# A change to a kernel

A Trainium2 kernel in raw Bass. Each change is traced through the code before it is run; then its result is given, and at the end why.

## The inputs

From the reference program:

~~~python
D_MODEL = 1024
BATCH = 1
SEQ = 1024
DEPTH = 2
DEC_BATCH = 1
DEC_SEQ = 32
PAST_LEN = 1024
CHUNK = 64
Q_BLOCK = 128
HEAD_DIM = 64
FOX_HEADS = 6
FOX_W = FOX_HEADS * HEAD_DIM
SWA_HEADS = 6
SWA_KV_HEADS = 2
SWA_GROUP = SWA_HEADS // SWA_KV_HEADS
SWA_W = SWA_HEADS * HEAD_DIM
SWA_KV_W = SWA_KV_HEADS * HEAD_DIM
WINDOW = 128
WINDOW_CHUNKS = WINDOW // CHUNK
MLA_HEADS = 4
MLA_Q_LORA = 256
MLA_KV_LORA = 128
MLA_NOPE = 64
MLA_ROPE = 32
MLA_V = 64
MLA_QK = MLA_NOPE + MLA_ROPE
MLA_W = MLA_HEADS * MLA_V
ROPE_BASE = 10000.0
MIX_W = FOX_W + SWA_W + MLA_W
D_FF = 2816
CONV_W = 3
EPS = 1e-6
NEG_INF = -1e30
IN_SIZES = (FOX_W, FOX_W, FOX_W, FOX_HEADS, SWA_W, SWA_KV_W, SWA_KV_W, MLA_Q_LORA, MLA_KV_LORA, MLA_ROPE)
IN_W = sum(IN_SIZES)
IN_CUTS = tuple(int(c) for c in np.cumsum(IN_SIZES)[:-1])
kernel_name = 'hybrid_fox_swa_mla_convffn_stream_step'
~~~

The reference program's inputs, by name, type and shape:

~~~text
x_prompt: float32 [1, 1024, 1024]
x_sample: float32 [1, 32, 1024]
cache_fox_k: float32 [2, 1, 1024, 6, 64]
cache_fox_v: float32 [2, 1, 1024, 6, 64]
cache_fox_logf: float32 [2, 1, 1024, 6]
cache_swa_k: float32 [2, 1, 128, 2, 64]
cache_swa_v: float32 [2, 1, 128, 2, 64]
cache_mla_ckv: float32 [2, 1, 1024, 128]
cache_mla_krope: float32 [2, 1, 1024, 32]
state_ffn_conv: float32 [2, 1, 2, 2816]
g_norm1: float32 [2, 1024]
w_in: float32 [2, 1024, 2214]
b_fox_f: float32 [2, 6]
g_fox_q: float32 [2, 64]
g_fox_k: float32 [2, 64]
g_swa_q: float32 [2, 64]
g_swa_k: float32 [2, 64]
swa_sinks: float32 [2, 6]
g_mla_cq: float32 [2, 256]
g_mla_ckv: float32 [2, 128]
w_mla_uq: float32 [2, 256, 384]
w_mla_ukv: float32 [2, 128, 512]
g_mla_q: float32 [2, 96]
g_mla_k: float32 [2, 96]
g_mix_out: float32 [2, 1024]
w_out: float32 [2, 1024, 1024]
g_norm2: float32 [2, 1024]
w_ffn_up: float32 [2, 1024, 5632]
w_ffn_conv: float32 [2, 3, 2816]
b_ffn_conv: float32 [2, 2816]
w_ffn_down: float32 [2, 2816, 1024]
~~~

## The kernel

This version passes the check below. Parts that the changes do not touch are left out, as marked.

~~~python
import math
from contextlib import ExitStack, contextmanager
import numpy as np
import concourse.bass as bass
from concourse import mybir
F32 = mybir.dt.float32
F32R = mybir.dt.float32r
ACT = mybir.ActivationFunctionType
ALU = mybir.AluOpType
AX = mybir.AxisListType.X
P = 128
D = 1024
# ... lines 13 to 15 left out
DEPTH = 2
# ... lines 17 to 19 left out
TT = QT + 1
# ... lines 21 to 28 left out
DFF = 2816
FC = DFF // P
CW = 3
# ... lines 32 to 36 left out
IN_W = 2214
WN = 246
WSTEPS = IN_W // WN
V_G1, V_G2, V_GM, V_CW, V_CB, V_ST = 0, 8, 16, 24, 24 + CW * FC, 24 + (CW + 1) * FC
V_N = V_ST + 2 * FC
# ... lines 42 to 45 left out
class Steps:
    def __init__(self, eng, sem, base=0):
        self.eng, self.sem, self.base, self.n = eng, sem, base, 0
# ... lines 49 to 52 left out
    def wait(self, n):
        self.eng.wait_ge(self.sem, self.base + n)
    def after(self, ins):
        self.wait(self.mark(ins))
def is_first(i):
    return isinstance(i, int) and i == 0
# ... lines 59 to 62 left out
C_ID, C_TRI, C_ONE, C_MFOX, C_MMLA, C_COS = 0, 128, 256, 384, 512, 640
# ... lines 64 to 103 left out
class Places:
# ... lines 105 to 110 left out
    WHI, WLO = 83776, 83776 + 24576
    SLOT = 8192
# ... lines 113 to 116 left out
    def at(self, name, shape, offset, dt=F32):
        return self.nc.alloc_sbuf_tensor_at(name, shape, dt, offset=self.base + offset, align_bytes=8)
FEATS = lambda k, l: [(V_G1, k.g_norm1[l].rearrange("(c p) -> c p", p=P)),
# ... lines 120 to 123 left out
class Rows:
    def __init__(self, k, lay):
        self.k, self.lay = k, lay
        sem = k.sems["vec"]
# ... lines 128 to 131 left out
    def load(self, sp):
        k, lay = self.k, self.lay
        for at, src in self.free:
            sp.dma_start(k.row[:, at:at + src.shape[1]], src[lay].partition_broadcast(P)).then_inc(self.rows_in, 16)
# ... lines 136 to 138 left out
        for at, n, d in ((R_FQ, HD, HD), (R_SQ, HD, HD), (R_MQ, MQK, MQK)):
            last = dve.tensor_scalar(row[:, at:at + n], row[:, at:at + n], float(d) ** -0.5, None, ALU.mult)
        last.then_inc(self.scaled, 1)
        dve.wait_ge(self.scaled, 1)
        mq = row[:, R_MQ:R_MQ + MQK]
        dve.tensor_tensor(mq, mq, row[:, R_MK:R_MK + MQK], ALU.mult).then_inc(self.scaled, 1)
class Load:
    def __init__(self, nc, k, places, bank):
        self.k, self.bank = k, bank
        sem = k.sems["tok"]
        (self.const_in, self.feats_in, self.vec_turned, self.vec_ready, self.tile_moved, self.turned, self.staged,
         self.gained, self.hi_done, self.lo_done, self.summed, self.rooted, self.inverted,
         self.cleared) = (sem[n] for n in ("const", "feat", "vt", "vr", "x", "t", "st", "g", "hi", "lo", "ss", "rt",
                                           "iv", "clr"))
        row = places.ROW_OF_PROJ
        self.xin = [places.at(f"xin{t}", [P, D], t * row) for t in range(TT)]
        self.stage = [places.at(f"xst{t}", [P, DC, P if t < QT else DEC], t * row + 4 * D) for t in range(TT)]
        self.vst = places.at("vstage", [P, 4, P], QT * row + 5120)
        self.gx = places.at("gained", [P, DC, TOK], places.LO)
        self.sqx = places.at("sqx", [P, D], places.WLO + places.SLOT)
        self.hi, self.lo = k.hi, k.lo
# ... lines 160 to 173 stand in the diff
        sp.dma_start(self.xin[t][0:n, :], src).then_inc(self.tile_moved[t], 16)
    def store(self, sp):
        for t in range(TT):
            n = self.rows(t)
            sp.wait_ge(self.staged, t + 1)
            sp.dma_start(self.k.x_dram[:, :, t * P:t * P + n], self.stage[t][:, :, :])\
                .then_inc(self.tile_moved[t], 16)
# ... lines 181 to 195 stand in the diff
        if t >= 2:
            pe.wait_ge(self.gained, t - 1)
            pe.wait_ge(self.staged, t - 1)
        for c in range(DC):
            last = pe.transpose(self.tile(t)[:, c, :], self.xin[t][0:n, c * P:(c + 1) * P], ident[0:n, 0:n])
        last.then_inc(self.turned, 1)
    def scalar_first(self, act):
        k = self.k
        act.wait_ge(self.const_in, 16)
# ... lines 205 to 216 stand in the diff
        else:
# ... lines 218 to 226 stand in the diff
    def vector_first(self, dve):
        dve.memset(self.k.rs1[:, :], 1.0).then_inc(self.cleared, 1)
        dve.wait_ge(self.vec_ready, 1)
    def vector(self, dve, t):
        n, k = self.rows(t), self.k
        at = slice(t * P, t * P + n)
# ... lines 233 to 248 stand in the diff
    def scale_ready(self, act, t):
        act.wait_ge(self.inverted, t + 1)
        act.wait_ge(self.tile_moved[t], 32)
def norm(nc, k, xT, hi, lo, vec, gain, tag, groups, also):
    with ExitStack() as s:
        G, HC = len(groups), DC // 2
        T = lambda n, shape: s.enter_context(nc.sbuf_tensor(n + tag, shape, F32))
        sq, hf, rs = T("nsq", [P, 2, DC, TN]), T("nhf", [P, 2, DC, TN]), T("nrs", [P, 2, G, TN])
        ps = s.enter_context(nc.psum_tensor("nps" + tag, [P, 2, G, 512], F32))
        sem = k.sems["norm"]
        squared, pool_squared, summed, logged, inverted, normed, hi_done, low, pool_low = (sem[n] for n in
                                                         ("sq", "ps", "sum", "ln", "rs", "hf", "hi", "lo", "lp"))
        ones = k.const[:, C_ONE:C_ONE + P]
        group_of = [g for g, (a, b) in enumerate(groups) for c in range(a, b)]
        cols = lambda t: slice(t * TN, (t + 1) * TN)
        half = lambda h: slice(h * HC, (h + 1) * HC)
        shared = HC + HC // 2
        with nc.Block() as block:
# ... lines 267 to 270 left out
            def _(act):
                def square(t):
                    if t >= 2:
                        act.wait_ge(summed, t - 1)
                    act.activation(sq[:, t % 2, half(0)], xT[:, half(0), cols(t)], ACT.Square).then_inc(squared, 1)
                def inverse_root(t):
# ... lines 277 to 279 left out
                    for g, (a, b) in enumerate(groups):
                        act.activation(rs[:, t % 2, g, :], ps[:, t % 2, g, 0:TN], ACT.Ln, scale=1.0 / (P * (b - a)),
                                       bias=k.const[:, C_EPS:C_EPS + 1]).then_inc(logged, 1)
# ... lines 283 to 287 left out
                for t in range(NT):
# ... lines 289 to 292 left out
                    for h in range(2):
                        act.wait_ge(normed, DC * t + HC * (h + 1))
                        act.activation(hi[:, half(h), cols(t)], hf[:, t % 2, half(h)], ACT.Copy).then_inc(hi_done, 1)
# ... lines 296 to 308 left out
            def _(dve):
                def low_half(t):
                    dve.wait_ge(hi_done, 2 * t + 1)
                    dve.tensor_tensor(lo[:, half(0), cols(t)], hf[:, t % 2, half(0)],
                                      hi[:, half(0), cols(t)].bitcast(F32), ALU.subtract).then_inc(low, 1)
                for t in range(NT):
                    dve.wait_ge(inverted, t + 1)
                    if t >= 2:
                        dve.wait_ge(low, t - 1)
# ... lines 318 to 325 left out
                dve.wait_ge(hi_done, 2 * NT)
# ... lines 327 to 329 left out
            def _(pool):
# ... lines 331 to 338 left out
                for t in range(NT):
                    pool.wait_ge(hi_done, 2 * t + 2)
# ... lines 341 to 343 left out
                    pool.tensor_tensor(lo[:, own, cols(t)], hf[:, t % 2, own],
                                       hi[:, own, cols(t)].bitcast(F32), ALU.subtract).then_inc(pool_low, 1)
# ... lines 346 to 351 left out
class ProjectIn:
    NB = 3
    def __init__(self, nc, k, lay, places, bank, proj, beside, rows):
        self.k, self.lay, self.bank, self.proj, self.beside, self.rows = k, lay, bank, proj, beside, rows
        S = places.SLOT
# ... lines 357 to 359 left out
        self.wlo = [places.at(f"wlo{tag}{b}", [P, DC, WN], places.WLO + b * S, F32R) for b in range(2)]
        sem = k.sems["win"]
        self.raw_in, self.hi_done, self.lo_done, self.tile_done, self.tile_free = (
            sem[n] for n in ("raw", "hi", "lo", "done", "tf"))
        self.per = TT // self.NB
    def steps(self, eng, body, first=0):
        for b in range(first, 2):
            body(0, b, b)
        with eng.Fori(1, WSTEPS // 2) as i:
            for b in range(2):
                body(i, b, 2 * i + b)
        body(WSTEPS // 2, 0, WSTEPS - 1)
    def columns_ready(self, eng, upto):
        for b in range(self.NB):
            eng.wait_ge(self.tile_free[b], self.per * w_in_steps(upto))
    def load_first(self, sp, b):
        sp.dma_start(self.raw[b][:, :, :], w_in_block(self.k, self.lay, b)).then_inc(self.raw_in[b], 16)
    def load(self, sp):
        def body(i, b, step):
            if is_first(i):
                return
            sp.wait_ge(self.lo_done[b], i)
            sp.dma_start(self.raw[b][:, :, :], w_in_block(self.k, self.lay, step)).then_inc(self.raw_in[b], 16)
        self.steps(sp, body)
        self.beside.load_store(sp, self.columns_ready)
    def low(self, pool, i, b):
        pool.wait_ge(self.hi_done[b], i + 1)
        if not (is_first(i) and b == 0):
            pool.wait_ge(self.lo_done[1 - b], i + b)
        pool.tensor_tensor(self.wlo[b][:, :, :], self.raw[b][:, :, :], self.whi[b][:, :, :].bitcast(F32), ALU.subtract)\
            .then_inc(self.lo_done[b], 1)
    def pool(self, pool, first):
        self.steps(pool, lambda i, b, step: self.low(pool, i, b), first)
    def split(self, act, step):
        i, b = divmod(step, 2)
        act.wait_ge(self.raw_in[b], 16 * i + 16)
        act.activation(self.whi[b][:, :, :], self.raw[b][:, :, :], ACT.Copy).then_inc(self.hi_done[b], 1)
# ... lines 397 to 413 stand in the diff
                self.beside.scalar_fox(act)
# ... lines 415 to 420 stand in the diff
                if is_first(step):
                    front.tensor_tile(pe, t)
                if not (is_first(step) and t < NB):
                    pe.wait_ge(self.tile_free[t % NB], step * per + t // NB)
                at = slice(t * P, t * P + n)
                for c in range(DC):
                    for m, (a, w) in enumerate(((k.hi, self.whi), (k.hi, self.wlo), (k.lo, self.whi))):
                        last = pe.matmul(bank[0:n, t % NB, 0:WN], a[:, c, at], w[b][:, c, :],
                                         start=(c == 0 and m == 0), stop=(c == DC - 1 and m == 2))
# ... lines 430 to 436 stand in the diff
        if t == 0:
# ... lines 438 to 449 stand in the diff
        prep.use(bank[:, 3:5, :])
        rows, ld = Rows(k, 0), Load(nc, k, places, bank)
        pin = ProjectIn(nc, k, 0, places, bank, proj, prep, rows)
        front = FrontOfFirst(ld)
        with nc.Block() as block:
# ... lines 455 to 477 stand in the diff
                ld.vector_first(dve)
                for t in range(TT):
                    ld.vector(dve, t)
                    if t:
                        ld.vector_root(dve, t - 1)
                ld.vector_root(dve, TT - 1)
                rows.scale(dve)
                dve.wait_ge(ld.tile_moved[QT], 32)
                prep.vector(dve, pin.columns_ready)
# ... lines 487 to 497 stand in the diff
        self.summed, self.rooted, self.inverted = sem["sum"], sem["rt"], sem["iv"]
# ... lines 499 to 507 stand in the diff
                n = P if i < QT else DEC
                last = pe.matmul(self.bank[0:n, 5, 2 * i:2 * i + 1], tail.acc[:, i * P:i * P + n], ones,
                                 start=True, stop=True)
            last.then_inc(self.summed, 1)
    def scalar_tile(self, act, t):
        if t:
            return
        k, eps = self.k, self.k.const[:, C_EPS:C_EPS + 1]
        act.wait_ge(self.summed, 1)
        sums = self.bank[:, 5, 0:2 * TT].rearrange("p (t two) -> p t two", two=2)
        act.activation(k.rs1[:, 0:QT], sums[:, 0:QT, 0], ACT.Sqrt, scale=1.0 / D, bias=eps)
        act.activation(k.rs1[0:DEC, QT:TT], sums[0:DEC, QT:TT, 0], ACT.Sqrt, scale=1.0 / D, bias=eps[0:DEC])\
            .then_inc(self.rooted, 1)
# ... lines 521 to 527 left out
class Prepare:
# ... lines 529 to 537 left out
    def __init__(self, nc, k, lay, places, proj):
        self.k, self.lay, self.proj = k, lay, proj
        small = [places.SMALL]
        def T(n, shape):
            at = small[0]
            small[0] = at + 4 * math.prod(shape[1:])
# ... lines 544 to 551 left out
        self.turn = T("fturn", [P, 2, TT, ROPE // 2])
        sem = k.sems["fox"]
        self.cached, self.stored, self.act_steps, self.dve_steps = (sem[n] for n in ("cl", "st", "act", "dve"))
# ... lines 555 to 559 left out
    def load_store(self, sp, columns_ready):
# ... lines 561 to 563 left out
        def out(dst, src):
            sp.dma_start(dst, src).then_inc(self.stored, 16)
# ... lines 566 to 571 left out
        for dst, dst_s, src in ((k.mla_ckv_p, k.mla_ckv_s, self.ckv), (k.mla_krope_p, k.mla_krope_s, self.kr)):
# ... lines 573 to 595 left out
        own.after(act.activation(e, ax, ACT.Exp, scale=-1.0))
# ... lines 597 to 662 left out
        for at, row in ((FOXH, R_FK), (0, R_FQ)):
# ... lines 664 to 667 left out
class SwaHeads:
    def __init__(self, nc, k, lay, s, proj):
        NH = SWAH + SWAKV
        self.k, self.lay, self.proj = k, lay, proj
        self.sq = s.enter_context(nc.sbuf_tensor("ssq" + k.tag, [P, TT, NH, HD], F32))
        self.ss = s.enter_context(nc.sbuf_tensor("sss" + k.tag, [P, TT, NH], F32))
        self.heads = proj[:, :, O_SQ:O_SV].rearrange("p t (h d) -> p t h d", d=HD)
        sem = k.sems["swa"]
        self.pool_steps, self.summed, self.inverse_steps, self.stored = (sem[n] for n in ("p", "sum", "inv", "st"))
    def store(self, sp):
        k, lay = self.k, self.lay
        sp.wait_ge(self.pool_steps, 3)
        for dst, src in ((k.swa_k_s[lay, 0, WIN - DEC:WIN], self.proj[0:DEC, QT, O_SK:O_SV]),
                         (k.swa_k_p[lay, 0], self.proj[:, QT - 1, O_SK:O_SV])):
            sp.dma_start(dst.rearrange("t h d -> t (h d)"), src).then_inc(self.stored, 16)
        sp.wait_ge(self.stored, 32)
    def pool(self, pool):
        own = Steps(pool, self.pool_steps)
        own.after(pool.tensor_tensor(self.sq[:, :, :, :], self.heads, self.heads, ALU.mult))
        pool.wait_ge(self.inverse_steps, 2)
        for a, n, row in ((SWAH, SWAKV, R_SK), (0, SWAH, R_SQ)):
            v = self.heads[:, :, a:a + n]
            own.after(pool.tensor_tensor(v, v, bcast(self.ss[:, :, a:a + n], [P, TT, n, HD], 3), ALU.mult))
            own.after(pool.tensor_tensor(v, v, bcast(self.k.row[:, row:row + HD], [P, TT, n, HD], 1, 1), ALU.mult))
    def vector(self, dve):
        dve.wait_ge(self.pool_steps, 1)
        dve.tensor_reduce(self.ss[:, :, :], self.sq[:, :, :, :], AX, ALU.add).then_inc(self.summed, 1)
# ... lines 695 to 700 left out
def fox_rows(nc, k, prep, frow):
    with ExitStack() as s:
        ps = s.enter_context(nc.psum_tensor("fps" + k.tag, [P, 2, 512], F32))
        psF = s.enter_context(nc.psum_tensor("fpsF" + k.tag, [P, QT, P], F32))
        sem = k.sems["fox"]
# ... lines 706 to 736 left out
def attend_prompt(nc, k, kind, heads, kdim, q_of, k_of, v_of, kv_of, yT, yc, frow=None, alibi=None):
# ... lines 738 to 750 left out
    NU = len(units)
    sink = 1 if swa else 0
    with own_semaphores(nc, "att", "clr ld x xh xl s m e n t tl th o y d iv pn dc", [("row", 2)]) as sem, \
            ExitStack() as s:
        T = lambda n, shape, dt=F32: s.enter_context(nc.sbuf_tensor(n + kind + k.tag, shape, dt))
        qT = [T("qT" + n, [96, RQ, 2, P], F32R) for n in ("hi", "lo")]
        kT = [T("kT" + n, [96, 2, 2, SEQ], F32R) for n in ("hi", "lo")]
        NPR = 3
        pr = T("pr", [P, NPR, 2, 512])
        pT = T("pT", [P, 2, 2, 2 if swa else QT, P])
        st = T("st", [P, 3, NU, 2])
# ... lines 762 to 764 left out
        psS = s.enter_context(nc.psum_tensor("psS" + kind + k.tag, [P, 2, 2, 512], F32))
        psX = s.enter_context(nc.psum_tensor("psX" + kind + k.tag, [P, 2, 2, P], F32))
        psT = s.enter_context(nc.psum_tensor("psT" + kind + k.tag, [P, 8, P], F32))
        psO = s.enter_context(nc.psum_tensor("psO" + kind + k.tag, [P, 512], F32))
        (cleared, loaded, row_in, x_done, x_hi, x_lo, scored, maxed, expd, normed, turned, t_low, t_high, mixed,
         y_done, dve_steps, inverted, pool_normed, dve_cleared) = (sem[n] for n in ("clr", "ld", "row", "x", "xh", "xl", "s", "m", "e", "n", "t", "tl",
                                                "th", "o", "y", "d", "iv", "pn", "dc"))
        ident = k.const[:, C_ID:C_ID + P]
# ... lines 773 to 783 left out
        with nc.Block() as block:
# ... lines 785 to 892 left out
            def _(act):
# ... lines 894 to 901 left out
                for m in range(NU + 3):
# ... lines 903 to 912 left out
                    if m < NU:
# ... lines 914 to 918 left out
                        for n, e in enumerate(es):
                            src, dst = psS[:, m % 2], pr[:, m % NPR]
                            if len(es) == 2:
                                src, dst = src[:, n, :], dst[:, n, :]
                            else:
                                src, dst = (v.rearrange("p e n -> p (e n)") for v in (src, dst))
# ... lines 925 to 989 left out
def attend_sample(nc, k, kind, heads, q_new, kunits, kdim, row_of, tiles, loads, yT, yc, fs=None, beside=None):
# ... lines 991 to 995 left out
    G = (heads + 3) // 4
# ... lines 997 to 1003 left out
    with own_semaphores(nc, "smp", "z qt qd x k s d m e n t o y", [("in", 3), ("xo", 2), ("to", 2)]) as sem, \
            ExitStack() as s:
        T = lambda n, shape: s.enter_context(nc.sbuf_tensor(n + "_s" + kind + k.tag, shape, F32))
# ... lines 1007 to 1010 left out
        st = T("st", [P, 4, G])
# ... lines 1012 to 1015 left out
        psS = s.enter_context(nc.psum_tensor("psS_s" + kind + k.tag, [P, NPC, 512], F32))
        psX = s.enter_context(nc.psum_tensor("psX_s" + kind + k.tag, [P, 2, 4, P], F32))
# ... lines 1018 to 1022 left out
        ident = k.const[:, C_ID:C_ID + P]
        engines = (nc.scalar, nc.vector)
        def unload(eng, b):
            for j in range(b, J, 2):
# ... lines 1027 to 1032 left out
                for m, (i, cnt) in enumerate(parts):
                    o = offs[ts[i]]
                    if cnt:
                        src = psX[0:n, b, i:i + cnt, :].rearrange("p t n -> p (t n)")
                        ww = cnt * P
                    else:
                        ww = tiles[ts[i]][0]
                        src = psX[0:n, b, i, 0:ww]
# ... lines 1041 to 1063 left out
        with nc.Block() as block:
# ... lines 1065 to 1081 left out
            def _(pe):
# ... lines 1083 to 1086 left out
                for j, (u, ts) in enumerate(jobs):
# ... lines 1088 to 1092 left out
                    for n, t in enumerate(ts):
                        r = tiles[t][0]
                        src = fs[0:r, t, :] if u == "f" else tiles[t][1](u)
# ... lines 1096 to 1219 left out
def mla_prepare(nc, k, lay, proj, qm, km, vm):
    KT = 2 * QT + 1
    ORDER = [*range(QT), 2 * QT, *range(QT, 2 * QT)]
    half = ROPE // 2
    NS = 4
    with ExitStack() as s:
        T = lambda n, shape: s.enter_context(nc.sbuf_tensor("m" + n + k.tag, shape, F32))
# ... lines 1227 to 1232 left out
        psX = s.enter_context(nc.psum_tensor("mpsX" + k.tag, [P, 2, 512], F32))
# ... lines 1234 to 1239 left out
        ident = k.const[:, C_ID:C_ID + P]
# ... lines 1241 to 1247 left out
        with nc.Block() as block:
# ... lines 1249 to 1348 left out
            def _(pe):
                def turn(m):
                    n, t = latents(ORDER[m])
                    if m >= 2:
                        pe.wait_ge(x_out, m - 1)
                    for c in range(3):
                        if t is None and c < 2:
                            continue
                        src = (ckc[:, ORDER[m] - QT, :] if t is None else
                               (cq[0:n, t, c * P:(c + 1) * P] if c < 2 else ckv[0:n, t, :]))
                        last = pe.transpose(psX[:, m % 2, c * P:c * P + n], src, ident[0:n, 0:n])
                    last.then_inc(turned, 1)
# ... lines 1361 to 1382 left out
class ProjectOut:
    O = DC * NT
    def __init__(self, nc, k, lay, places, bank, raw, whi, wlo):
        self.k, self.lay, self.bank, self.raw = k, lay, bank, raw
        self.whi, self.wlo = whi[:, 2:4], wlo[:, 2:4]
        S, tag = places.SLOT, f"_{lay}"
# ... lines 1389 to 1421 left out
    def low(self, pool, m):
        b = m % 2
        pool.wait_ge(self.hi_w[b], m // 2 + 1)
        if m:
            pool.wait_ge(self.lo_w[1 - b], (m + 1) // 2)
        pool.tensor_tensor(self.wlo[:, b], self.raw[:, b], self.whi[:, b].bitcast(F32), ALU.subtract)\
            .then_inc(self.lo_w[b], 1)
# ... lines 1429 to 1453 left out
    def pool(self, pool, next_low):
        for m in range(DC):
            if m + 1 < DC:
                self.low(pool, m + 1)
            for t in range(NT):
                o = m * NT + t
                pool.wait_ge(self.squared, o + 1)
                acc, sq = self.rsb[:, self.cols(o)], self.sq[:, o % 2, :]
                if m == 0:
                    pool.tensor_copy(acc, sq).then_inc(self.squares_added, 1)
                else:
                    pool.wait_ge(self.squares_added, o - NT + 1)
                    pool.tensor_tensor(acc, acc, sq, ALU.add).then_inc(self.squares_added, 1)
            if m >= DC - 2:
                next_low(pool, m - DC + 2)
# ... lines 1469 to 1487 left out
        bank = self.bank
# ... lines 1489 to 1508 left out
class ConvFFN:
    PAIRS = FC // 2
    EXT = CW - 1
    RW = TOK + 2 * EXT
    CL = RW - EXT
    SB = SEQ + EXT
    A0, B0, D0, D1, A1, B1 = range(6)
    REST = SEQ - 2 * TN
    def __init__(self, nc, k, lay, places, bank, raw, whi, wlo, pout):
        self.k, self.lay, self.bank, self.raw, self.whi, self.wlo, self.pout = k, lay, bank, raw, whi, wlo, pout
# ... lines 1519 to 1527 left out
        sem = k.sems["ffn"]
# ... lines 1529 to 1534 left out
        vec = k.vec[lay]
        self.vec = vec
        self.vcw = vec[:, V_CW:V_CB].rearrange("p (w c) -> p w c", c=FC)
        self.vst = vec[:, V_ST:V_N].rearrange("p (t c) -> p t c", c=FC)
# ... lines 1539 to 1544 left out
    def load_first(self, sp, b):
        sp.dma_start(self.raw[:, b], up_block(self.k, self.lay, b * DFF)).then_inc(self.raw_in[b], 16)
# ... lines 1547 to 1552 left out
    def load(self, sp):
        def body(g, roles, n0):
            for o, r in enumerate(roles):
                if is_first(g) and o < 2:
                    continue
                if r in (self.D0, self.D1):
                    src = self.down[bass.ds(2 * (g - 1) + (r - self.D0), 1)].rearrange("j p m n -> p (j m) n")
                else:
                    col = (2 * g + (r >= self.A1)) * P + (DFF if r in (self.B0, self.B1) else 0)
                    src = up_block(self.k, self.lay, col)
# ... lines 1563 to 1576 left out
    def low(self, pool, n, o, r):
        if not is_first(n):
            pool.wait_ge(self.split, n)
        pool.wait_ge(self.hi_done, n + 1)
        pool.tensor_tensor(self.wlo[:, r], self.raw[:, o % 2], self.whi[:, r].bitcast(F32), ALU.subtract)\
            .then_inc(self.split, 1)
# ... lines 1583 to 1589 left out
    def pool(self, pool):
        A0, B0, D0, D1, A1, B1 = range(6)
        def body(g, n0, last=False):
            zero = is_first(g)
            if not zero:
                self.low(pool, n0 + 2, 0, D0)
                self.low(pool, n0 + 3, 1, D1)
            self.scale(pool, g, 0)
            at = n0 + (2 if zero else 4)
            self.low(pool, at, 0, A1)
            self.low(pool, at + 1, 1, B1)
            if not last:
                self.low(pool, at + 2, 0, A0)
                self.low(pool, at + 3, 1, B0)
            self.scale(pool, g, 1)
            if last:
                self.low(pool, at + 2, 0, D0)
                self.low(pool, at + 3, 1, D1)
        body(0, 0)
        with pool.Fori(1, self.PAIRS - 1) as g:
            body(g, self.before(g))
        body(self.PAIRS - 1, self.before(self.PAIRS - 1), last=True)
    def tensor(self, pe, behind):
        k, whi, wlo, bank, pout = self.k, self.whi, self.wlo, self.bank, self.pout
# ... lines 1614 to 1631 left out
        def up_chunk(g, e, n):
# ... lines 1633 to 1636 left out
            pe.wait_ge(self.split, n + 2)
# ... lines 1638 to 1650 left out
        with pe.Fori(1, self.PAIRS) as g:
            n0 = self.before(g)
            up_chunk(g, 0, n0)
            pe.wait_ge(self.split, n0 + 4)
# ... lines 1655 to 1660 left out
        pe.wait_ge(self.row_done, FC)
        pe.wait_ge(self.b_out, 6 * g)
        pe.transpose(bank[0:2 * self.EXT * FC, 5, 0:P], self.tail[:, :, :].rearrange("p t c -> p (t c)"),
                     k.const[:, C_ID:C_ID + P]).then_inc(self.t_done, 1)
        pe.wait_ge(self.split, self.before(g) + 2)
# ... lines 1666 to 1670 left out
    def high_first(self, act, b):
        act.wait_ge(self.raw_in[b], 16)
        act.activation(self.whi[:, (self.A0, self.B0)[b]], self.raw[:, b], ACT.Copy).then_inc(self.hi_done, 1)
    def scalar(self, act):
        A0, B0, D0, D1, A1, B1 = range(6)
        EXT, RW, SB, CL, PAIRS, ax, cb, uhi = self.EXT, self.RW, self.SB, self.CL, self.PAIRS, self.ax, self.cb, self.uhi
        act.wait_ge(self.cleared, 2)
        def high_weights(g, roles, o):
            peeled = isinstance(g, int)
            for r in roles:
# ... lines 1681 to 1691 left out
                act.activation(self.whi[:, r], self.raw[:, o % 2], ACT.Copy).then_inc(self.hi_done, 1)
                o += 1
        def rows_of(g, e):
# ... lines 1695 to 1697 left out
            act.activation(ax[:, e, SB:SB + EXT], self.vst[:, :, bass.ds(ch, 1)].rearrange("p t c -> p (t c)"),
                           ACT.Copy).then_inc(self.state_in, 1)
            act.wait_ge(self.a_out, 6 * g + (3 * e + NT))
            tl_v = lambda a: self.tail[:, a:a + EXT, bass.ds(ch, 1)].rearrange("p t c -> p (t c)")
            act.activation(tl_v(0), ax[:, e, SEQ:SEQ + EXT], ACT.Copy)
            act.activation(tl_v(EXT), ax[:, e, RW - EXT:RW], ACT.Copy).then_inc(self.row_done, 1)
            act.wait_ge(self.conv_done, 2 * g + (e + 1))
            act.activation(cb[:, e, :], cb[:, e, :], ACT.Gelu_apprx_tanh).then_inc(self.gelu_done, 1)
        def high_of(g, e):
# ... lines 1707 to 1710 left out
            act.activation(uhi[:, e, SEQ:TOK], cb[:, e, SB:CL], ACT.Copy).then_inc(self.u_hi, 1)
        def body(g, last=False):
# ... lines 1713 to 1729 left out
        act.activation(self.tl[:, :], self.bank[0:2 * EXT * FC, 5, 0:P], ACT.Copy).then_inc(self.t_out, 1)
    def vector(self, dve, behind):
        EXT, SB, CL, RW, REST, ax, cb, bank, rsb = (self.EXT, self.SB, self.CL, self.RW, self.REST, self.ax, self.cb,
                                                    self.bank, self.rsb)
# ... lines 1734 to 1738 left out
        def rows_of(g, e):
# ... lines 1740 to 1743 left out
            for t in range(NT):
                dve.wait_ge(self.a_done, 6 * g + (3 * e + t + 1))
                if t < NT - 1:
                    dve.tensor_tensor(ax[:, e, EXT + t * TN:EXT + (t + 1) * TN], bank[:, t, 0:TN],
                                      rsb[:, self.cols(t)], ALU.mult).then_inc(self.a_out, 1)
                else:
                    dve.tensor_tensor(ax[:, e, EXT + t * TN:EXT + SEQ], bank[:, t, 0:REST], rsb[:, t * TN:SEQ],
                                      ALU.mult)
                    dve.tensor_tensor(ax[:, e, SB + EXT:RW], bank[:, t, REST:TN], rsb[:, SEQ:TOK], ALU.mult)\
                       .then_inc(self.a_out, 1)
        def conv_of(g, e):
            ch = 2 * g + e
            own = Steps(dve, self.conv_steps, 4 * g + 2 * e)
            dve.wait_ge(self.a_out, 6 * g + (3 * e + NT))
# ... lines 1758 to 1778 left out
        def low_of(g, e):
# ... lines 1780 to 1783 left out
            dve.tensor_tensor(self.ulo[:, e, SEQ:TOK], cb[:, e, SB:CL], self.uhi[:, e, SEQ:TOK].bitcast(F32),
                              ALU.subtract).then_inc(self.u_lo, 1)
# ... lines 1786 to 1811 left out
class Tail:
    O = DC * NT
    def __init__(self, k, lay, ffn):
        self.k, self.ffn, self.gain = k, ffn, k.vec[lay + 1][:, V_G1:V_G1 + DC]
        self.acc, self.sq = ffn.pout.rsb, ffn.pout.sq
        sem = k.sems["next"]
        self.hi_done, self.lo_done, self.squared, self.squares_added, self.x_stored = (
            sem[n] for n in ("hi", "lo", "sq", "acc", "st"))
# ... lines 1820 to 1828 left out
    def scalar(self, act):
        for o in range(self.O):
# ... lines 1831 to 1833 left out
            act.activation(self.k.hi[:, m, at], x, ACT.Copy, scale=self.gain[:, m:m + 1]).then_inc(self.hi_done, 1)
            if o >= 2:
                act.wait_ge(self.squares_added, o - 1)
            act.activation(self.sq[:, o % 2, :], x, ACT.Square).then_inc(self.squared, 1)
    def low_part(self, dve, o):
        m, at = self.place(o)
        dve.wait_ge(self.hi_done, o + 1)
        dve.scalar_tensor_tensor(self.k.lo[:, m, at], self.ffn.xT[:, m, at], self.gain[:, m:m + 1],
                                 self.k.hi[:, m, at].bitcast(F32), ALU.mult, ALU.subtract).then_inc(self.lo_done, 1)
# ... lines 1843 to 1847 left out
    def pool(self, pool):
        for o in range(self.O):
            m, at = self.place(o)
            pool.wait_ge(self.squared, o + 1)
            acc, sq = self.acc[:, at], self.sq[:, o % 2, :]
            if m == 0:
                pool.tensor_copy(acc, sq).then_inc(self.squares_added, 1)
            else:
                pool.wait_ge(self.squares_added, o)
                pool.tensor_tensor(acc, acc, sq, ALU.add).then_inc(self.squares_added, 1)
class StoreTokens:
    NB = 3
    def __init__(self, nc, k, lay, places, bank, ffn):
        self.k, self.bank, self.ffn = k, bank, ffn
        self.xout = [places.at(f"xout{b}", [P, D], places.WHI + o) for b, o in enumerate((0, 4096, 16384))]
        sem = k.sems["out"]
# ... lines 1864 to 1869 left out
    def turn(self, pe, t):
        n, ident = self.rows(t), self.k.const[:, C_ID:C_ID + P]
        upto = DC * (1 + (t * P + n - 1) // TN)
        self.ffn.added(pe, upto - 2)
        self.ffn.added(pe, upto - 1)
        if t == 0:
            pe.wait_ge(self.ffn.t_out, 1)
        if t >= self.NB:
            pe.wait_ge(self.copied, t - self.NB + 1)
        for c in range(DC):
            last = pe.transpose(self.tile(t)[:, c * P:(c + 1) * P], self.ffn.xT[:, c, t * P:t * P + n], ident)
        last.then_inc(self.turned, 1)
# ... lines 1882 to 1884 left out
    def scalar(self, act):
        for t in range(TT):
# ... lines 1887 to 1889 left out
            act.activation(self.xout[t % self.NB][0:self.rows(t), :], self.tile(t), ACT.Copy).then_inc(self.copied, 1)
# ... lines 1891 to 1899 left out
def layer_out(nc, k, lay, places, y_hi, y_lo, raw, proj, prep):
    last = lay == DEPTH - 1
    with nc.psum_tensor(f"bank_b{lay}", [P, 8, 512], F32) as bank:
# ... lines 1903 to 1905 left out
        ffn = ConvFFN(nc, k, lay, places, bank, raw, whi, wlo, pout)
        if last:
            out = StoreTokens(nc, k, lay, places, bank, ffn)
        else:
            prep.use(bank[:, 3:5, :])
            rows, tail = Rows(k, lay + 1), Tail(k, lay, ffn)
            pin, front = ProjectIn(nc, k, lay + 1, places, bank, proj, prep, rows), FrontOfNext(k, bank, tail, ffn)
        with nc.Block() as block:
            @block.sync
            def _(sp):
# ... lines 1916 to 1924 left out
                else:
                    sp.wait_ge(ffn.b_done, 6 * ffn.PAIRS)
# ... lines 1927 to 1953 left out
            def _(dve):
# ... lines 1955 to 1957 left out
                else:
                    ffn.vector(dve, lambda o: tail.vector(dve, o))
                    front.vector(dve)
# ... lines 1961 to 1963 left out
                    prep.vector(dve, pin.columns_ready)
            @block.gpsimd
            def _(pool):
                pout.low(pool, 0)
                pout.pool(pool, ffn.low_first)
                ffn.pool(pool)
                if not last:
                    pin.low(pool, 0, 0)
                    tail.pool(pool)
                    pin.pool(pool, 1)
def restart(nc, sems):
    with nc.Block() as block:
        @block.gpsimd
        def _(pool):
            for x in sems:
                pool.sem_clear(x)
@contextmanager
def own_semaphores(nc, name, singles, several=()):
    with ExitStack() as s:
        one = lambda n: s.enter_context(nc.semaphore(f"{name}_{n}"))
        sem = {n: one(n) for n in singles.split()}
        for n, m in several:
            sem[n] = [one(f"{n}{i}") for i in range(m)]
        yield sem
        restart(nc, [x for v in sem.values() for x in (v if isinstance(v, list) else [v])])
def program(nc, k):
# ... lines 1990 to 1997 stand in the diff
        d = one(name, singles)
        for n, m in several:
            d[n] = many(f"{name}_{n}", m)
        for v in d.values():
            layer.extend(v if isinstance(v, list) else [v])
        k.sems[name] = d
    group("vec", "r d")
    group("norm", "sq ps sum ln rs hf hi lo lp")
    group("win", "", [("raw", 2), ("hi", 2), ("lo", 2), ("done", 3), ("tf", 3)])
    group("next", "sum rt iv hi lo sq acc st")
    group("fox", "cl st act dve f fc ft rh")
    group("swa", "p sum inv st")
    group("mla", "w c dve t xo q k qo ko ksq ksum qsum z inv")
    group("wout", "xh xl sq acc sum ln rs xa", [("raw", 2), ("hi", 2), ("lo", 2), ("x", 2), ("done", 2), ("add", 2),
                                              ("xo", 2)])
    group("ffn", "clr hi split a ao row cs conv gelu b bo uh ul t to st si sc", [("raw", 2), ("p", 2), ("po", 2)])
    with ExitStack() as s:
        T = lambda n, shape, dt=F32: s.enter_context(nc.sbuf_tensor(n, shape, dt))
        k.const = T("const", [P, C_N])
        k.identr, k.mfoxr, k.mmlar = (T(n, [P, P], F32R) for n in ("identr", "mfoxr", "mmlar"))
        k.vec, k.row, k.rs1 = [T(f"vec{l}", [P, V_N]) for l in range(DEPTH)], T("row", [P, R_N]), T("rs1", [P, TT + 1])
        places = Places(nc, nc.sbuf_base)
        k.hi = places.at("x_hi", [P, DC, TOK], places.HI, F32R)
        k.lo = places.at("x_lo", [P, DC, TOK], places.LO, F32R)
        proj = places.at("proj", [P, TT, IN_W], places.PROJ)
        prep = [Prepare(nc, k, l, places, proj) for l in range(DEPTH)]
        first_layer_in(nc, k, places, proj, prep[0])
        for lay in range(DEPTH):
            k.tag = f"_{lay}"
            y_hi, y_lo, raw = mixers(nc, k, lay, places, proj, prep[lay], layer)
            layer_out(nc, k, lay, places, y_hi, y_lo, raw, proj, prep[min(lay + 1, DEPTH - 1)])
def mixers(nc, k, lay, places, proj, prep, used):
    left, right = ExitStack(), ExitStack()
    def rt(n, shape, dt=F32, where=right):
        return where.enter_context(nc.sbuf_tensor(n + k.tag, shape, dt, side="right"))
    def keep(stack, n, size):
        stack.enter_context(nc.sbuf_tensor(n + k.tag, [P, size // 4], F32))
# ... lines 2035 to 2085 left out
    def first_blocks(sp):
        for b in range(2):
            sp.dma_start(raw[:, b], w_out_block(k, lay, b)).then_inc(k.sems["wout"]["raw"][b], 16)
# ... lines 2089 to 2117 left out
    for name, shape in _OUTS:
# ... lines 2119 to 2124 left out
~~~

## The check

Each version is built for the chip and then run in the instruction-level simulator with its race detector on. The run must end, and the outputs must be finite and agree with the reference within bounds. A version can fail by a data race, a semaphore race, a deadlock, NaN or inf, wrong values, a read of memory that it has not written, or a refusal by the build. The simulator fills memory that was never written with NaN and refuses most reads of bytes that still belong to an earlier tile.

## Change 1, to the kernel above

~~~diff
--- before.py
+++ after.py
@@ -160,14 +160,13 @@
         self.rest = V_N - P
     def rows(self, t):
         return P if t < QT else DEC
-    def vectors(self, sp):
+    def vectors(self, sp, l):
         k, split = self.k, P - V_ST
-        for l in range(DEPTH):
-            for at, src in FEATS(k, l):
-                sp.dma_start(self.vst[at:at + src.shape[0], 2 * l, :], src).then_inc(self.feats_in, 16)
-            state = k.state_ffn_conv[l, 0].rearrange("t (c p) -> (t c) p", p=P)
-            sp.dma_start(self.vst[V_ST:P, 2 * l, :], state[0:split]).then_inc(self.feats_in, 16)
-            sp.dma_start(self.vst[0:self.rest, 2 * l + 1, :], state[split:2 * FC]).then_inc(self.feats_in, 16)
+        for at, src in FEATS(k, l):
+            sp.dma_start(self.vst[at:at + src.shape[0], 2 * l, :], src).then_inc(self.feats_in[l], 16)
+        state = k.state_ffn_conv[l, 0].rearrange("t (c p) -> (t c) p", p=P)
+        sp.dma_start(self.vst[V_ST:P, 2 * l, :], state[0:split]).then_inc(self.feats_in[l], 16)
+        sp.dma_start(self.vst[0:self.rest, 2 * l + 1, :], state[split:2 * FC]).then_inc(self.feats_in[l], 16)
     def tokens(self, sp, t):
         k, n = self.k, self.rows(t)
         src = k.x_prompt[t * P:t * P + n] if t < QT else k.x_sample
@@ -181,15 +180,15 @@
     def tile(self, t):
         return self.bank[:, 3 + 2 * (t % 2):5 + 2 * (t % 2), :].rearrange("p b n -> p (b n)").rearrange(
             "p (c n) -> p c n", n=P)[:, :, 0:self.rows(t)]
-    def turn_vectors(self, pe):
+    def turn_vectors(self, pe, l):
         ident = self.k.const[:, C_ID:C_ID + P]
         pe.wait_ge(self.const_in, 16)
-        pe.wait_ge(self.feats_in, 16 * 7 * DEPTH)
-        for l in range(DEPTH):
-            pe.transpose(self.bank[:, 7, 2 * l * P:(2 * l + 1) * P], self.vst[:, 2 * l, :], ident)
-            last = pe.transpose(self.bank[:, 7, (2 * l + 1) * P:(2 * l + 1) * P + self.rest],
-                                self.vst[0:self.rest, 2 * l + 1, :], ident[0:self.rest, 0:self.rest])
-        last.then_inc(self.vec_turned, 1)
+        pe.wait_ge(self.feats_in[l], 16 * 7)
+        if l:
+            pe.wait_ge(self.vec_ready, l)
+        pe.transpose(self.bank[:, 7, 2 * l * P:(2 * l + 1) * P], self.vst[:, 2 * l, :], ident)
+        pe.transpose(self.bank[:, 7, (2 * l + 1) * P:(2 * l + 1) * P + self.rest], self.vst[0:self.rest, 2 * l + 1, :],
+                     ident[0:self.rest, 0:self.rest]).then_inc(self.vec_turned, 1)
     def turn(self, pe, t):
         n, ident = self.rows(t), self.k.const[:, C_ID:C_ID + P]
         pe.wait_ge(self.tile_moved[t], 16)
@@ -205,12 +204,15 @@
         act.activation(k.identr[:, :], k.const[:, C_ID:C_ID + P], ACT.Copy)
         act.activation(k.mfoxr[:, :], k.const[:, C_MFOX:C_MFOX + P], ACT.Copy)
         act.activation(k.mmlar[:, :], k.const[:, C_MMLA:C_MMLA + P], ACT.Copy)
-        act.wait_ge(self.vec_turned, 1)
-        for l in range(DEPTH):
-            last = act.activation(k.vec[l][:, :], self.bank[:, 7, 2 * l * P:2 * l * P + V_N], ACT.Copy)
-        last.then_inc(self.vec_ready, 1)
+    def scalar_vectors(self, act, l):
+        act.wait_ge(self.vec_turned, l + 1)
+        act.activation(self.k.vec[l][:, :], self.bank[:, 7, 2 * l * P:2 * l * P + V_N], ACT.Copy)\
+            .then_inc(self.vec_ready, 1)
     def scalar(self, act, t):
         n, k = self.rows(t), self.k
+        act.wait_ge(self.gained, t + 1)
+        at = slice(t * P, t * P + n)
+        act.activation(self.hi[:, :, at], self.gx[:, :, at], ACT.Copy).then_inc(self.hi_done, 1)
         act.wait_ge(self.tile_moved[t], 16)
         if t:
             act.wait_ge(self.summed, t)
@@ -218,9 +220,6 @@
             act.wait_ge(self.cleared, 1)
         act.activation(self.sqx[0:n, :], self.xin[t][0:n, :], ACT.Square,
                        accum_out=k.rs1[0:n, t:t + 1]).then_inc(self.summed, 1)
-        act.wait_ge(self.gained, t + 1)
-        at = slice(t * P, t * P + n)
-        act.activation(self.hi[:, :, at], self.gx[:, :, at], ACT.Copy).then_inc(self.hi_done, 1)
         act.wait_ge(self.summed, t + 1)
         act.activation(k.rs1[:, t:t + 1], k.rs1[:, t:t + 1], ACT.Sqrt, scale=1.0 / D,
                        bias=k.const[:, C_EPS:C_EPS + 1]).then_inc(self.rooted, 1)
@@ -233,16 +232,18 @@
         dve.wait_ge(self.turned, t + 1)
         g = bcast(k.vec[0][:, V_G1:V_G1 + DC], [P, DC, n], 2)
         dve.tensor_tensor(self.gx[:, :, at], self.tile(t), g, ALU.mult).then_inc(self.gained, 1)
+        if t == 0:
+            self.low(dve, 0)
         dve.tensor_copy(self.stage[t][:, :, :], self.tile(t)).then_inc(self.staged, 1)
     def vector_root(self, dve, t):
         k = self.k
         dve.wait_ge(self.rooted, t + 1)
         dve.reciprocal(k.rs1[:, t:t + 1], k.rs1[:, t:t + 1]).then_inc(self.inverted, 1)
-    def pool(self, pool, t):
+    def low(self, eng, t):
         n = self.rows(t)
         at = slice(t * P, t * P + n)
-        pool.wait_ge(self.hi_done, t + 1)
-        pool.tensor_tensor(self.lo[:, :, at], self.gx[:, :, at], self.hi[:, :, at].bitcast(F32), ALU.subtract)\
+        eng.wait_ge(self.hi_done, t + 1)
+        eng.tensor_tensor(self.lo[:, :, at], self.gx[:, :, at], self.hi[:, :, at].bitcast(F32), ALU.subtract)\
             .then_inc(self.lo_done, 1)
     def split_to(self, pe, t):
         pe.wait_ge(self.lo_done, t + 1)
@@ -397,17 +398,17 @@
     def scalar(self, act, front):
         k, proj, per, NB = self.k, self.proj, self.per, self.NB
         for step in range(WSTEPS):
-            if step + 1 < WSTEPS and not (step == 0 and front.splits_late):
+            if step + 1 < WSTEPS and step:
                 self.split(act, step + 1)
             for t in range(TT):
                 n, col = P if t < QT else DEC, w_in_column(step)
                 if step == 0:
                     front.scalar_tile(act, t)
+                    if t == front.splits_at:
+                        self.split(act, 1)
                 act.wait_ge(self.tile_done[t % NB], step * per + (t // NB + 1))
                 act.activation(proj[0:n, t, col:col + WN], self.bank[0:n, t % NB, 0:WN], ACT.Copy,
                                scale=k.rs1[0:n, t:t + 1]).then_inc(self.tile_free[t % NB], 1)
-            if step == 0 and front.splits_late:
-                self.split(act, 1)
             if step == w_in_steps(IN_W):
                 self.beside.scalar_latents(act)
             if step == w_in_steps(O_G + FOXH):
@@ -415,6 +416,8 @@
     def tensor(self, pe, front):
         k, per, NB, bank = self.k, self.per, self.NB, self.bank
         def body(i, b, step):
+            if is_first(step):
+                front.tensor_first(pe)
             pe.wait_ge(self.lo_done[b], i + 1)
             for t in range(TT):
                 n = P if t < QT else DEC
@@ -430,7 +433,7 @@
                 last.then_inc(self.tile_done[t % NB], 1)
         self.steps(pe, body)
 class FrontOfFirst:
-    splits_late = True
+    splits_at = 5
     def __init__(self, load):
         self.ld = load
     def scalar_tile(self, act, t):
@@ -438,12 +441,17 @@
             self.ld.scalar(act, 0)
         if t + 1 < TT:
             self.ld.scalar(act, t + 1)
+        if t == 3:
+            self.ld.scalar_vectors(act, 1)
         self.ld.scale_ready(act, t)
+    def tensor_first(self, pe):
+        self.ld.turn(pe, 0)
+        self.ld.turn(pe, 1)
     def tensor_tile(self, pe, t):
-        if t == 0:
-            self.ld.turn(pe, 0)
-        if t + 1 < TT:
+        if t and t + 1 < TT:
             self.ld.turn(pe, t + 1)
+        if t == 2:
+            self.ld.turn_vectors(pe, 1)
         self.ld.split_to(pe, t)
 def first_layer_in(nc, k, places, proj, prep):
     with nc.psum_tensor("bank_a", [P, 8, 512], F32) as bank:
@@ -455,23 +463,25 @@
             @block.sync
             def _(sp):
                 sp.dma_start(k.const[:, :], k.consts).then_inc(ld.const_in, 16)
-                ld.vectors(sp)
+                pin.load_first(sp, 0)
                 ld.tokens(sp, 0)
-                pin.load_first(sp, 0)
+                ld.vectors(sp, 0)
                 for t in range(1, TT):
                     ld.tokens(sp, t)
+                ld.vectors(sp, 1)
                 pin.load_first(sp, 1)
                 rows.load(sp)
                 ld.store(sp)
                 pin.load(sp)
             @block.tensor
             def _(pe):
-                ld.turn_vectors(pe)
+                ld.turn_vectors(pe, 0)
                 pin.tensor(pe, front)
             @block.scalar
             def _(act):
                 ld.scalar_first(act)
                 pin.split(act, 0)
+                ld.scalar_vectors(act, 0)
                 pin.scalar(act, front)
             @block.vector
             def _(dve):
@@ -487,11 +497,14 @@
             @block.gpsimd
             def _(pool):
                 pin.low(pool, 0, 0)
-                for t in range(TT):
-                    ld.pool(pool, t)
+                for t in range(1, TT):
+                    ld.low(pool, t)
                 pin.pool(pool, 1)
 class FrontOfNext:
-    splits_late = False
+    splits_at = 0
+    def tensor_first(self, pe):
+        pe.wait_ge(self.ffn.a_out, 6 * self.ffn.PAIRS)
+        pe.wait_ge(self.ffn.t_out, 1)
     def __init__(self, k, bank, tail, ffn):
         self.k, self.bank, self.tail, self.ffn = k, bank, tail, ffn
         sem = k.sems["next"]
@@ -499,9 +512,6 @@
     def tensor_tile(self, pe, t):
         tail, ones = self.tail, self.k.const[:, C_ONE:C_ONE + 1]
         pe.wait_ge(tail.lo_done, DC * (1 + (min(t * P + P, TOK) - 1) // TN))
-        if t == 0:
-            pe.wait_ge(self.ffn.a_out, 6 * self.ffn.PAIRS)
-            pe.wait_ge(self.ffn.t_out, 1)
         if t == 2:
             pe.wait_ge(tail.squares_added, DC * NT)
             for i in range(TT):
@@ -1990,8 +2000,8 @@
     alloc = lambda n: nc.alloc_semaphore(n)
     many = lambda n, m: [alloc(f"{n}{i}") for i in range(m)]
     one = lambda name, singles: {n: alloc(f"{name}_{n}") for n in singles.split()}
-    k.sems = {"tok": one("tok", "const feat vt vr t st g hi lo ss rt iv clr"), "out": one("out", "t c")}
-    k.sems["tok"]["x"] = many("tok_x", TT)
+    k.sems = {"tok": one("tok", "const vt vr t st g hi lo ss rt iv clr"), "out": one("out", "t c")}
+    k.sems["tok"]["x"], k.sems["tok"]["feat"] = many("tok_x", TT), many("tok_feat", DEPTH)
     k.sems["out"]["s"] = many("out_stored", StoreTokens.NB)
     layer = []
     def group(name, singles, several=()):
~~~

### Trace

1. Hunks in diff order.
- `vectors(sp, l)`: one layer per call, counted on `feats_in[l]`.
- `turn_vectors(pe, l)`: bank 7, one layer per call; waits for `feats_in[l]` 112 and, for l = 1, `vec_ready` 1.
- `scalar_vectors(act, l)`: waits for `vec_turned` l+1, fills `vec[l]`, increments `vec_ready`.
- `Load.scalar`: the copy `gx` → `hi` now precedes the Square into `sqx`.
- `Load.vector`: for t = 0 DVE runs `low`, between `gained` and `staged`.
- `low(eng, t)`: the former `pool`.
- `ProjectIn.scalar`: step 0 splits block 1 at `front.splits_at` (5, or 0 for the later layer), formerly at the end of step 0 for the first layer.
- `ProjectIn.tensor`: calls `tensor_first`.
- `FrontOfFirst`: `turn(0)` and `turn(1)` move ahead; vectors of layer 1 at t = 2 (PE) and t = 3 (ACT).
- Sync, PE, ACT and Pool blocks: new order of loads and calls; Pool does `low` for t = 1..8.
- `FrontOfNext`: two waits moved into `tensor_first`.
- `feat` becomes two semaphores.

2. Do the vector DMA counts fit? TT = 9, FC = 22, V_ST = 24 + 88 = 112, V_N = 156, rest = 28, split = 16. The old wait was 16·7·DEPTH, hence seven DMAs a layer; now 16·7 = 112 on each semaphore. With one semaphore per layer, no layer-1 completion can fill layer 0's count. Closed.

3. Could PE write bank 7 while ACT reads it? Layer 0 uses columns 0:156 and layer 1 uses 256:412, one bank. The Trainium skill's "PSUM — Partial Sum Buffer" says that disjoint columns of one bank and quadrant still collide. PE's `if l: pe.wait_ge(self.vec_ready, l)` holds layer 1 until ACT's copy of layer 0 finishes, and ACT reads layer 1 only after `vec_turned` 2. Tiles use banks 3–4 and 5–6, matmuls 0–2. Closed.

4. Does `proj` overwrite `vst` before the later layer-1 transpose? `vst` sits at QT*row + 5120, in token tile 8's row. ACT writes that row only at t = 8, after `scalar_vectors(act, 1)` at t = 3 has waited for `vec_turned` 2. Those PE reads are finished. Closed.

5. Is the start free of a cycle? PE: `turn(0)`, `turn(1)`, then at t = 0 `split_to` waits for `lo_done` 1. DVE: `vec_ready` 1, `turned` 1, `gained` → 1, then waits for `hi_done` 1. ACT in `scalar(0)` needs `gained` 1 and gives `hi_done` 1. DVE gives `lo_done` 1, `staged` 1, then tile 1. PE at t = 1 runs `turn(2)`, which waits for `gained` 1 and `staged` 1. In a middle trip, ACT at t = 3 needs tile 4, which PE turns at its own t = 3 after matmul tile 2; banks 0–2 are initially free, and `tile_free` is waited on only after the turn. At the last trip no `turn(9)` occurs. Block 1's load is queued before `ld.store`, so the load that its split at t = 5 waits for is not held by the stores. No cycle.

6. Can increments of `lo_done` by two engines be confused? Pool's first is `low(1)`, which needs `hi_done` 2, hence `gained` 2, from DVE's instruction behind `low(dve, 0)`. The Trainium skill's PSUM page calls the VectorE queue strict FIFO, and the tile-1 product follows. DVE's increment for tile 0 therefore leads Pool's. PE's wait for 1 means tile 0. Closed, with the dependence on same-engine completion order noted.

7. Is `gx` overwritten too early by `lo`? Both lie at `places.LO`. DVE's `low(0)` waits for `hi_done` 1, after ACT's read of `gx`; its own product was done by then because ACT waited for `gained` 1. Elementwise in place; `stage` reads the PSUM tile rather than `gx`. Closed.

8. What else lives at Load's scratch? `self.sqx = places.at("sqx", [P, D], places.WLO + places.SLOT)` covers WLO+8192 to WLO+12288 bytes. `self.wlo` uses `places.WLO + b * S` with `S = places.SLOT`; `wlo[1]` covers WLO+8192 for 8·246·4 = 7872 bytes. The two share all 4096 bytes of `sqx`. Which lines keep them apart?

9. In the old order, `split(act, 1)` came after all nine tiles, so `hi_done[1]` of the projection implied all nine Squares. Additionally the Square preceded the `hi` copy, so token `hi_done` 9 implied Square 8. Both orderings are altered.

10. New order on ACT, step 0: t = 5 runs `scalar(6)`, then `split(act, 1)`: projection `hi_done[1]` becomes 1. At t = 6, `scalar(7)`. At t = 7, `scalar(8)`: wait for `gained` 9, `hi` copy, token `hi_done` 9, wait for `tile_moved[8]` and `summed` 8, then Square of `xin[8]` into `sqx[0:32, :]`.

11. New order on Pool: `pin.low(0,0)`, `ld.low(1)` … `ld.low(8)`, then `pin.pool(pool, 1)`. The last token low waits for `hi_done` 9, which is given before Square 8. The next call, `low(pool, 0, 1)`, waits for projection `hi_done[1]` ≥ 1 (met at t = 5) and `lo_done[0]` ≥ 1 (met early), then writes `wlo[1]` on all 128 partitions.

12. Does anything else hold Pool? It waits for neither `summed`, `rooted` nor `inverted`. `ld.low(8)` is 8·32 = 256 elements, short beside ACT's 1024-element Square that starts behind the same `hi` copy. ACT and Pool have no order between Square 8 and the `wlo[1]` write. If Pool starts first, Square 8 could even corrupt `wlo[1]` on partitions 0–31. Squares 0–7 precede the ninth `hi` copy in ACT's queue and are covered; only the last tile is exposed.

13. The later layer: `split(act, 1)` follows `scalar_tile(0)`, which waits for `summed` from PE at t = 2. PE needs no freed bank for tiles 0–2 there, so this ends. `tensor_first` performs the moved waits before any matmul. No fault.

14. Weighing: steps 2–7 and 13 close. Steps 8–12 leave two writes to the same SBUF bytes, ACT's last `sqx` Square and Pool's `wlo[1]` subtraction, with no semaphore path between them, and close in time. The forecast is a data race in the first layer's input block.

Verdict before the run: it fails with a data race (chance of passing: 6 in 100).

### Result

The version failed with a data race.

~~~text
RaceCondition: Single-core race (core 0)
WRITE(wlo_01_94) without proper synchronization with prior op WRITE(sqx_88) which is Activation instruction #40, but this WRITE is only synchronized with Activation instructions through #39.
Prior Instruction I-1572 : ACT Activation wait:S[tok_ss]>=8 out=[dt.float32@sqx_88_set:[[1024, 32], [1, 1024]], dt.float32@rs1_set+8:[[10, 32], [1, 1]]] in=[dt.float32@xin8_76_set:[[1024, 32], [1, 1024]], 0, 1, 0] func=ActivationFunctionType.Square  update:S[tok_ss]++1
Current Instruction I-2014 :  PL TensorTensor wait:S[win_lo0]>=1 out=[dt.float32r@wlo_01_94_set:[[1968, 128], [1, 1968]]] in=[dt.float32@wraw_01_90_set:[[1968, 128], [1, 1968]], dt.float32@whi_01_92_set:[[1968, 128], [1, 1968]]] op=AluOpType.subtract  update:S[win_lo1]++1
~~~

## Trying a fix

Steps 8 to 12 found it: sqx_88 is Square 8, Activation #40; wlo_01_94 is Pool's I-2014, waiting only for win_lo0 and ordered only through #39. Pool needs tok_ss 9, the count after that Square; waiting there leaves ACT's new copy-first order and early split intact.

~~~diff
--- before.py
+++ after.py
@@ -500,4 +500,5 @@
                 for t in range(1, TT):
                     ld.low(pool, t)
+                pool.wait_ge(ld.summed, TT)
                 pin.pool(pool, 1)
 class FrontOfNext:
~~~

Each Square increments tok_ss once, so 9 covers all writes to sqx before Pool touches wlo[1]. The risk is a cycle: Square 8 needs gained 9 and earlier token work, but nothing from Pool behind the new wait, and all token lows precede it. PE needs wlo[1] only at step 1. Later steps and the second layer were hidden by the stop, though their moved waits trace cleanly. Chance of passing: 90 in 100.

The patched version passed the check.

The run confirms that the wait for `summed` at `TT` orders the ninth Square before Pool's write to `wlo[1]`, and the check finds no other fault; the patched version was not run on a chip. The try says that I-2014 waits only for `win_lo0`, which is the wait that its printed line carries; `low` also waits for the projection's `hi_done[1]` before it. That count comes from the split at t = 5 and does not cover Square 8 either. It cures the fault and keeps every hunk. It gives up only Pool's start on block 1 beside that Square. Restoring the Square ahead of the `hi` copy should also serve, but takes back that reorder.

## Why change 1 failed

The deciding rule is in the Trainium skill's "Trainium Architecture — The Big Picture": engines run in parallel and are ordered only by semaphores. Before the change each Square preceded its token `hi` copy, and the split of block 1 followed all nine, so either count that Pool waited for covered the last Square.

On a chip. The fault is exposed there too: a late Square could spoil `wlo[1]` on partitions 0–31. Whether real timing reaches this is not run; at the pages' rates ACT likely stays ahead.

The trace in hindsight. The forecast was right. Steps 8 to 12 decided it, and they hold: shared bytes, early split, copy before Square, and no wait left on the last Square. The added wait alone made the check pass, which bears that out. Step 6's single `lo_done` counter, fed by DVE and then Pool, stands unchanged in the patched version, so the checker accepts it; completion order on a chip rests on the VectorE queue being strict FIFO. Step 2's seven DMAs rested on the old wait constant, since part of `FEATS` is left out. Step 13's later layer was not reached by the failing run; the patched version ran through it.

To carry over. When an operation moves behind a semaphore increment it used to precede, or that increment is issued earlier, list every buffer that the operation reads or writes and check whether another engine reuses those bytes on the strength of that increment, with no other wait that orders the two.
